# DSA value projection computed dim-major like the keys, then turned to token rows on the PE through the second DSA bank

A Trainium2 kernel in raw Bass, reviewed for correctness before it was run.

## The reference

~~~python
import math
import jax
import jax.numpy as jnp
from jax import lax
import numpy as np
D_MODEL = 2048
BATCH = 1
SEQ = 256
DEPTH = 2
N_META = 16
CHUNK = 64
Q_BLOCK = 128
NORM_EPS = 1e-6
A_HEADS = 8
A_HEAD_DIM = 128
A_Q_RANK = 512
A_KV_RANK = 256
IDX_HEADS = 16
IDX_DIM = 64
TOPK_MAX = 256
TOPK_FRAC = 4
B_HEADS = 8
B_HEAD_DIM = 128
CONV_K = 4
C_HEADS = 8
C_QK_DIM = 256
C_V_DIM = 512
ROT_BASE = 10000.0
D_FF = -(-8 * D_MODEL // (3 * 256)) * 256
A_WIDTH = A_HEADS * A_HEAD_DIM
B_WIDTH = B_HEADS * B_HEAD_DIM
HY_IN_SIZES = (A_Q_RANK, A_KV_RANK, IDX_DIM, IDX_HEADS, 3 * B_WIDTH, B_WIDTH, B_HEADS, B_HEADS)
HY_IN_COLS = sum(HY_IN_SIZES)
C_QK_WIDTH = C_HEADS * C_QK_DIM
C_V_WIDTH = C_HEADS * C_V_DIM
RET_IN_SIZES = (C_QK_WIDTH, C_QK_WIDTH, C_V_WIDTH, C_V_WIDTH)
RET_IN_COLS = sum(RET_IN_SIZES)
N_EVEN = (DEPTH + 1) // 2
N_ODD = DEPTH // 2
kernel_name = 'hybrid_dsa_gdn_retention_trunk'
def _split(x, sizes):
    out, start = [], 0
    for s in sizes:
        out.append(x[..., start:start + s])
        start += s
    return out
def _rms(x):
    xf = x.astype(jnp.float32)
    return xf * lax.rsqrt(jnp.mean(xf * xf, axis=-1, keepdims=True) + NORM_EPS)
def rmsnorm(x, gain):
    return (_rms(x) * gain.astype(jnp.float32)).astype(x.dtype)
def l2norm(x):
    xf = x.astype(jnp.float32)
    return (xf * lax.rsqrt(jnp.sum(xf * xf, axis=-1, keepdims=True) + NORM_EPS)).astype(x.dtype)
def _to_chunks(a):
    front = (-N_META) % CHUNK
    a = jnp.pad(a, [(0, 0), (front, 0)] + [(0, 0)] * (a.ndim - 2))
    b, tp = a.shape[:2]
    a = a.reshape((b, tp // CHUNK, CHUNK) + a.shape[2:])
    return jnp.moveaxis(a, 3, 1)
def _from_chunks(a, t):
    b, h, n, c, d = a.shape
    a = a.reshape(b, h, n * c, d)[:, :, n * c - t:]
    return jnp.moveaxis(a, 1, 2)
def _causal_conv(x, w):
    c = x.shape[-1]
    return lax.conv_general_dilated(
        x, w.reshape(CONV_K, 1, c).astype(x.dtype), window_strides=(1,),
        padding=[(CONV_K - 1, 0)], dimension_numbers=('NWC', 'WIO', 'NWC'),
        feature_group_count=c)
def _rotate_pairs(x, pos):
    d = x.shape[-1]
    inv = 1.0 / (ROT_BASE ** jnp.linspace(0.0, 1.0, d // 2, dtype=jnp.float32))
    ang = pos.astype(jnp.float32)[:, None] * inv[None, :]
    cos, sin = jnp.cos(ang)[:, None, :], jnp.sin(ang)[:, None, :]
    x1 = x[..., 0::2].astype(jnp.float32)
    x2 = x[..., 1::2].astype(jnp.float32)
    y = jnp.stack([x1 * cos - x2 * sin, x1 * sin + x2 * cos], axis=-1)
    return y.reshape(x.shape).astype(x.dtype)
def dsa_attention(c_q, c_kv, k_idx_raw, w_idx_raw, q_norm, w_uq, w_qidx, kv_norm, w_ukv,
                  kidx_norm, n_ctx):
    b, t, _ = c_q.shape
    cq = rmsnorm(c_q, q_norm)
    q = (cq @ w_uq).reshape(b, t, A_HEADS, A_HEAD_DIM)
    q_idx = (cq @ w_qidx).reshape(b, t, IDX_HEADS, IDX_DIM)
    kv = (rmsnorm(c_kv, kv_norm) @ w_ukv).reshape(b, t, A_HEADS, 2 * A_HEAD_DIM)
    k, v = kv[..., :A_HEAD_DIM], kv[..., A_HEAD_DIM:]
    k_idx = rmsnorm(k_idx_raw, kidx_norm).astype(jnp.float32)
    w_idx = w_idx_raw.astype(jnp.float32) * (IDX_HEADS * IDX_DIM) ** -0.5
    top_k = min(TOPK_MAX, n_ctx // TOPK_FRAC)
    scale = A_HEAD_DIM ** -0.5
    n_blk = -(-t // Q_BLOCK)
    pad = n_blk * Q_BLOCK - t
    key_pos = jnp.arange(t)
    def blocks(a):
        a = jnp.pad(a, [(0, 0), (0, pad)] + [(0, 0)] * (a.ndim - 2))
        return jnp.moveaxis(a.reshape((b, n_blk, Q_BLOCK) + a.shape[2:]), 1, 0)
    def one_block(args):
        blk, q_b, qi_b, wi_b = args
        q_pos = blk * Q_BLOCK + jnp.arange(Q_BLOCK)
        causal = key_pos[None, :] <= q_pos[:, None]
        dots = jax.nn.relu(jnp.einsum('bqhd,bsd->bqhs', qi_b.astype(jnp.float32), k_idx))
        score = jnp.einsum('bqh,bqhs->bqs', wi_b, dots)
        score = jnp.where(causal[None], score, -jnp.inf)
        _, sel = lax.top_k(score, top_k)
        valid = sel <= q_pos[None, :, None]
        k_sel = jax.vmap(lambda kk, ii: kk[ii])(k, sel)
        v_sel = jax.vmap(lambda vv, ii: vv[ii])(v, sel)
        logits = jnp.einsum('bqhd,bqkhd->bqhk', q_b, k_sel).astype(jnp.float32) * scale
        logits = jnp.where(valid[:, :, None, :], logits, -jnp.inf)
        p = jax.nn.softmax(logits, axis=-1).astype(v.dtype)
        return jnp.einsum('bqhk,bqkhd->bqhd', p, v_sel)
    out = lax.map(one_block, (jnp.arange(n_blk), blocks(q), blocks(q_idx), blocks(w_idx)))
    out = jnp.moveaxis(out, 0, 1).reshape(b, n_blk * Q_BLOCK, A_WIDTH)
    return out[:, :t]
def _chunk_gated_delta(q, k, v, beta, g):
    f32 = jnp.float32
    t = q.shape[1]
    qc, kc, vc = (_to_chunks(a.astype(f32)) for a in (q, k, v))
    bc = _to_chunks(beta[..., None])[..., 0]
    gcum = jnp.cumsum(_to_chunks(g[..., None])[..., 0], axis=-1)
    lower = jnp.tril(jnp.ones((CHUNK, CHUNK), bool))
    strict = jnp.tril(jnp.ones((CHUNK, CHUNK), bool), -1)
    decay = jnp.exp(jnp.where(lower, gcum[..., :, None] - gcum[..., None, :], -jnp.inf))
    kb = kc * bc[..., None]
    a_mat = jnp.where(strict, jnp.einsum('bhnid,bhnjd->bhnij', kb, kc) * decay, 0.0)
    eye = jnp.eye(CHUNK, dtype=f32)
    t_mat = lax.linalg.triangular_solve(eye + a_mat, jnp.broadcast_to(eye, a_mat.shape),
                                        left_side=True, lower=True, unit_diagonal=True)
    u = t_mat @ (vc * bc[..., None])
    w = t_mat @ (kb * jnp.exp(gcum)[..., None])
    qk = jnp.einsum('bhnid,bhnjd->bhnij', qc, kc) * decay
    qg = qc * jnp.exp(gcum)[..., None]
    kd = kc * jnp.exp(gcum[..., -1:] - gcum)[..., None]
    g_last = jnp.exp(gcum[..., -1])
    def step(state, xs):
        u_i, w_i, qg_i, qk_i, kd_i, gl_i = xs
        v_new = u_i - w_i @ state
        o_i = qg_i @ state + qk_i @ v_new
        state = state * gl_i[..., None, None] + jnp.swapaxes(kd_i, -1, -2) @ v_new
        return state, o_i
    b, h = qc.shape[:2]
    state0 = jnp.zeros((b, h, B_HEAD_DIM, B_HEAD_DIM), f32)
    xs = tuple(jnp.moveaxis(a, 2, 0) for a in (u, w, qg, qk, kd, g_last))
    _, o = lax.scan(step, state0, xs)
    return _from_chunks(jnp.moveaxis(o, 0, 2), t)
def gated_deltanet(qkv, z, beta_raw, a_raw, conv_w, a_log, dt_bias, o_norm):
    b, t, _ = qkv.shape
    f32 = jnp.float32
    qkv = jax.nn.silu(_causal_conv(qkv, conv_w))
    q, k, v = _split(qkv, (B_WIDTH, B_WIDTH, B_WIDTH))
    shp = (b, t, B_HEADS, B_HEAD_DIM)
    q = l2norm(q.reshape(shp)) * B_HEAD_DIM ** -0.5
    k = l2norm(k.reshape(shp))
    v = v.reshape(shp)
    beta = jax.nn.sigmoid(beta_raw.astype(f32))
    g = -jnp.exp(a_log.astype(f32)) * jax.nn.softplus(a_raw.astype(f32) + dt_bias.astype(f32))
    o = _chunk_gated_delta(q, k, v, beta, g)
    o = rmsnorm(o, o_norm) * jax.nn.silu(z.reshape(shp).astype(f32))
    return o.reshape(b, t, B_WIDTH).astype(qkv.dtype)
def _chunk_retention(q, k, v):
    f32 = jnp.float32
    t = q.shape[1]
    qc, kc, vc = (_to_chunks(a.astype(f32)) for a in (q, k, v))
    log_gamma = jnp.log(1.0 - 2.0 ** (-5.0 - jnp.arange(C_HEADS, dtype=f32)))
    pos = jnp.arange(CHUNK, dtype=f32)
    rel = pos[:, None] - pos[None, :]
    dmask = jnp.where(rel >= 0, jnp.exp(jnp.maximum(rel, 0.0)[None] * log_gamma[:, None, None]), 0.0)
    scores = jnp.einsum('bhnid,bhnjd->bhnij', qc, kc) * dmask[None, :, None]
    o_intra = scores @ vc
    q_decay = jnp.exp((pos + 1.0)[None, :] * log_gamma[:, None])
    k_decay = jnp.exp((CHUNK - 1.0 - pos)[None, :] * log_gamma[:, None])
    chunk_decay = jnp.exp(CHUNK * log_gamma)
    qd = qc * q_decay[None, :, None, :, None]
    kd = kc * k_decay[None, :, None, :, None]
    def step(r, xs):
        qd_i, kd_i, v_i = xs
        o_i = qd_i @ r
        r = r * chunk_decay[None, :, None, None] + jnp.swapaxes(kd_i, -1, -2) @ v_i
        return r, o_i
    b, h = qc.shape[:2]
    r0 = jnp.zeros((b, h, C_QK_DIM, C_V_DIM), f32)
    _, o_inter = lax.scan(step, r0, tuple(jnp.moveaxis(a, 2, 0) for a in (qd, kd, vc)))
    return _from_chunks(o_intra + jnp.moveaxis(o_inter, 0, 2), t)
def hybrid_mixer(h, w_in, q_norm, w_uq, w_qidx, kv_norm, w_ukv, kidx_norm,
                 conv_w, a_log, dt_bias, o_norm, w_out, n_ctx):
    c_q, c_kv, k_idx, w_idx, qkv, z, beta_raw, a_raw = _split(h @ w_in, HY_IN_SIZES)
    o_a = dsa_attention(c_q, c_kv, k_idx, w_idx, q_norm, w_uq, w_qidx, kv_norm, w_ukv,
                        kidx_norm, n_ctx)
    o_b = gated_deltanet(qkv, z, beta_raw, a_raw, conv_w, a_log, dt_bias, o_norm)
    return jnp.concatenate([o_a, o_b], axis=-1) @ w_out
def retention_mixer(h, w_in, w_out):
    b, t, _ = h.shape
    q, k, v, gate = _split(h @ w_in, RET_IN_SIZES)
    pos = jnp.arange(t)
    q = _rotate_pairs(q.reshape(b, t, C_HEADS, C_QK_DIM), pos)
    k = _rotate_pairs(k.reshape(b, t, C_HEADS, C_QK_DIM), pos) * C_QK_DIM ** -0.5
    o = _chunk_retention(q, k, v.reshape(b, t, C_HEADS, C_V_DIM))
    o = _rms(o).astype(h.dtype).reshape(b, t, C_V_WIDTH)
    return (jax.nn.silu(gate) * o) @ w_out
def swiglu(h, w_gate, w_up, w_down):
    return (jax.nn.silu(h @ w_gate) * (h @ w_up)) @ w_down
def setup_inputs(seed: int = 0) -> dict:
    key = jax.random.key(seed)
    keys = iter(jax.random.split(key, 32))
    f32 = jnp.float32
    def normal(shape, scale):
        return jax.random.normal(next(keys), shape, f32) * scale
    def gain(shape):
        return 1.0 + normal(shape, 0.02)
    ne, no = N_EVEN, N_ODD
    a_log = jnp.log(jax.random.uniform(next(keys), (ne, B_HEADS), f32, 1.0, 16.0))
    dt = jnp.exp(jax.random.uniform(next(keys), (ne, B_HEADS), f32,
                                    math.log(1e-3), math.log(1e-1)))
    return {
        'x': normal((BATCH, SEQ, D_MODEL), 1.0),
        'meta_tokens': normal((N_META, D_MODEL), 1.0),
        'mix_norm_pre': gain((DEPTH, D_MODEL)),
        'mix_norm_post': gain((DEPTH, D_MODEL)),
        'ffn_norm_pre': gain((DEPTH, D_MODEL)),
        'ffn_norm_post': gain((DEPTH, D_MODEL)),
        'hy_w_in': normal((ne, D_MODEL, HY_IN_COLS), D_MODEL ** -0.5),
        'dsa_q_norm': gain((ne, A_Q_RANK)),
        'dsa_w_uq': normal((ne, A_Q_RANK, A_WIDTH), A_Q_RANK ** -0.5),
        'dsa_w_qidx': normal((ne, A_Q_RANK, IDX_HEADS * IDX_DIM), A_Q_RANK ** -0.5),
        'dsa_kv_norm': gain((ne, A_KV_RANK)),
        'dsa_w_ukv': normal((ne, A_KV_RANK, 2 * A_WIDTH), A_KV_RANK ** -0.5),
        'dsa_kidx_norm': gain((ne, IDX_DIM)),
        'gdn_conv_w': normal((ne, CONV_K, 3 * B_WIDTH), CONV_K ** -0.5),
        'gdn_a_log': a_log,
        'gdn_dt_bias': dt + jnp.log(-jnp.expm1(-dt)),
        'gdn_o_norm': gain((ne, B_HEAD_DIM)),
        'hy_w_out': normal((ne, A_WIDTH + B_WIDTH, D_MODEL), (A_WIDTH + B_WIDTH) ** -0.5),
        'ret_w_in': normal((no, D_MODEL, RET_IN_COLS), D_MODEL ** -0.5),
        'ret_w_out': normal((no, C_V_WIDTH, D_MODEL), C_V_WIDTH ** -0.5),
        'ffn_w_gate': normal((DEPTH, D_MODEL, D_FF), D_MODEL ** -0.5),
        'ffn_w_up': normal((DEPTH, D_MODEL, D_FF), D_MODEL ** -0.5),
        'ffn_w_down': normal((DEPTH, D_FF, D_MODEL), D_FF ** -0.5),
    }
def reference(x, meta_tokens, mix_norm_pre, mix_norm_post, ffn_norm_pre, ffn_norm_post,
              hy_w_in, dsa_q_norm, dsa_w_uq, dsa_w_qidx, dsa_kv_norm, dsa_w_ukv, dsa_kidx_norm,
              gdn_conv_w, gdn_a_log, gdn_dt_bias, gdn_o_norm, hy_w_out,
              ret_w_in, ret_w_out, ffn_w_gate, ffn_w_up, ffn_w_down):
    b, seq, _ = x.shape
    meta = jnp.broadcast_to(meta_tokens[None].astype(x.dtype), (b, N_META, D_MODEL))
    h = jnp.concatenate([meta, x], axis=1)
    for layer in range(DEPTH):
        i = layer // 2
        u = rmsnorm(h, mix_norm_pre[layer])
        if layer % 2 == 0:
            u = hybrid_mixer(u, hy_w_in[i], dsa_q_norm[i], dsa_w_uq[i], dsa_w_qidx[i],
                             dsa_kv_norm[i], dsa_w_ukv[i], dsa_kidx_norm[i], gdn_conv_w[i],
                             gdn_a_log[i], gdn_dt_bias[i], gdn_o_norm[i], hy_w_out[i], seq)
        else:
            u = retention_mixer(u, ret_w_in[i], ret_w_out[i])
        h = h + rmsnorm(u, mix_norm_post[layer])
        u = swiglu(rmsnorm(h, ffn_norm_pre[layer]), ffn_w_gate[layer], ffn_w_up[layer],
                   ffn_w_down[layer])
        h = h + rmsnorm(u, ffn_norm_post[layer])
    return h[:, N_META:]
_drawn_inputs = setup_inputs
def setup_inputs(seed=0):
    import zlib
    import numpy as np
    out = dict(_drawn_inputs(seed))
    spreads = {}
    factors = {'ffn_norm_post': 2.968, 'dsa_kv_norm': 4.69, 'gdn_o_norm': 8.0}
    for name, (base, spread) in spreads.items():
        noise = np.random.default_rng([zlib.crc32(name.encode()), seed]).standard_normal(out[name].shape)
        drawn = base * np.exp(spread * noise) if base else spread * noise
        out[name] = jnp.asarray(drawn.astype(out[name].dtype))
    for name, factor in factors.items():
        out[name] = (out[name] * factor).astype(out[name].dtype)
    return out
~~~

## The kernel before

This version passed the check below.

Parts that the change does not touch are left out, as marked.

~~~python
from contextlib import ExitStack
import numpy as np
import concourse.bass as bass
from concourse import mybir
F32 = mybir.dt.float32
F32R = mybir.dt.float32r
ACT = mybir.ActivationFunctionType
ALU = mybir.AluOpType
AX = mybir.AxisListType
P = 128
D = 2048
META = 16
SEQ = 256
T = META + SEQ
KC = D // P
DFF = 5632
HEADS = 8
EPS = 1e-6
BLK = [(0, 128), (128, 128), (256, 16)]
ROW = [(0, 128), (128, 256), (384, 272)]
ROWS_W = 656
TOPK = 64
IDX_HEADS = 16
IDX_DIM = 64
CH = 91
NCH = 3
LP = CH * NCH
LEVELS = 7
HALF = DFF // P // 2
SUB = HALF // 2
TROW = [(0, 0, 272), (272, 128, 144), (416, 256, 16)]
RROW = [(0, 0, 256), (256, 112, 144), (400, 240, 16)]
MASKED = -1.0e30
NONCAUSAL = -3.0e38
TAKEN = -3.4e38
TAKEN_EDGE = -3.3e38
# ... lines 37 to 49 left out
LAG = 3
INDEX_Q = (12, 24, 12)
def head_at(i):
    if isinstance(i, int) and i < LAG:
        return [(8, 16, 8, 4), (14, 32, 20, 7), (18, 40, 24, 9)][i]
    return 6 * i + 6, 11 * i + 18, 6 * i + 12, 3 * i + 3
def dsa_at(a):
    if isinstance(a, int) and a > HEADS - LAG:
        return LAST_AT[f"dsa{a}"]
    return 6 * a + 22, 11 * a + 48, 6 * a + 28, 3 * a + 11
EARLY_K = [0, 1, 2, 3, 4, 8, 9, 10, 11, 12, 13, 14]
LATE_K = [5, 6, 7, 15]
EARLY_W = len(EARLY_K) * P
# ... lines 63 to 79 left out
LAST_AT, SLOT_FREE = last_table()
# ... lines 81 to 85 left out
def trunk(nc, a, out):
    ctx = ExitStack()
    st = stage_table()
    with ctx:
        def sb(name, shape, dt=F32, c=ctx):
            return c.enter_context(nc.sbuf_tensor(name, shape, dt))
        def sem(name):
            return ctx.enter_context(nc.semaphore(name))
# ... lines 94 to 100 left out
        w_hi = sb("w_hi", [P, 2, 16 * P], F32R)
        w_lo = sb("w_lo", [P, 2, 16 * P], F32R)
        gains = sb("gains", [P, 8, KC])
        ones = sb("ones", [P, P])
        ident = sb("ident", [P, P])
        sq = sb("sq", [P, 2, T])
        r_pre = sb("r_pre", [P, T])
        r_post = sb("r_post", [P, T])
        r_col = sb("r_col", [P, 3])
        sq_sum = sb("sq_sum", [P, T])
        eps_col = sb("eps_col", [P, 2])
        scratch = sb("scratch", [P, 2])
        flat = u[:, :, :].rearrange("p c t -> p (c t)")
        with ExitStack() as early:
            q_index = sb("q_index", [P, 8, T], F32, early)
        with ExitStack() as first:
            y_hi = sb("y_hi", [P, KC, T], F32R, first)
            y_lo = sb("y_lo", [P, KC, T], F32R, first)
            cq_hi = sb("cq_hi", [P, 4, T], F32R, first)
            cq_lo = sb("cq_lo", [P, 4, T], F32R, first)
            ckv_hi = sb("ckv_hi", [P, 2, 3 * P], F32R, first)
            ckv_lo = sb("ckv_lo", [P, 2, 3 * P], F32R, first)
            kidx = sb("kidx", [P, T], F32, first)
            bias = sb("bias", [P, ROWS_W], F32, first)
            lat_gain = sb("lat_gain", [P, 8], F32, first)
            widx = sb("widx", [P, 3, IDX_HEADS], F32, first)
            levels = sb("levels", [CH, LEVELS, CH], F32, first)
            upto = sb("upto", [CH, CH], F32, first)
            conv_w = sb("conv_w", [P, HEADS, 3, 4], F32, first)
            gb8 = sb("gb8", [HEADS, 2, LP], F32, first)
            gsel = sb("gsel", [HEADS, 2, LP], F32, first)
            decay8 = sb("decay8", [HEADS, 4], F32, first)
            cols = sb("cols", [CH, 4, NCH, HEADS], F32, first)
            conv_in = sb("conv_in", [P, 3, 3 + T], F32, first)
# ... lines 135 to 192 left out
        ps = ctx.enter_context(nc.psum_tensor("ps", [P, 8, 512], F32))
# ... lines 194 to 220 left out
        LA = Steps(sem("lat_act"), "squared rooted hi_q hi_kv beta_exp exp ln a_exp decayed")
        LP_ = Steps(sem("lat_pe"), "summed index_w columns")
        LV = Steps(sem("lat_dve"), "recip norm_q norm_kv lo shifted dt max abs one packed softplus nea decay "
                   "scan0 scan1 scan2 widx cols01 cols3")
        dots = sem("dots")
        relued = sem("relued")
        scored = sem("scored")
        TV = Steps(sem("top_dve"), " ".join(f"m{i} r{i}" for i in range(TOPK // 8)) + " chosen")
        causal = sem("causal")
        bias_done = sem("bias_done")
        CV = Steps(sem("conv_dve"), "t00 t01 t02 t03 t10 t11 t12 t13 t20 t21 t22 t23")
        CA = Steps(sem("conv_act"), "silu0 silu1 silu2 gate")
        DP = Steps(sem("dsa_pe"), "logits turned attended")
        DV = Steps(sem("dsa_dve"), "scored maxed recips y_lo")
        DA = Steps(sem("dsa_act"), "values exped probs turned y_hi")
        GP = Steps(sem("gdn_pe"), "sums spread scores turned tm0 "
                   + " ".join(f"y{i} z{i} zt{i}" for i in range(1, LEVELS - 1))
                   + f" y{LEVELS - 1} zt{LEVELS - 1} w v0 k0 v1 k1 v2 o2")
        GA = Steps(sem("gdn_act"), "squared ln rnorm decayed decmat tm0 "
                   + " ".join(f"y{i}" for i in range(1, LEVELS)) + " w vn0 vn1 vn2")
        GV = Steps(sem("gdn_dve"), "select kq kb arg masked mats at0 tt0 rows "
                   + " ".join(f"tm{i} tt{i}" for i in range(1, LEVELS - 1)) + f" tt{LEVELS - 1} s0 s1")
        GG = Steps(sem("gdn_pool"), " ".join(f"lev{i}" for i in range(1, LEVELS)))
        FP = Steps(sem("gate_pe"), "osum")
        FA = Steps(sem("gate_act"), "o ln rnorm y_hi")
        FV = Steps(sem("gate_dve"), "om0 om1 y_lo")
        RP = Steps(sem("ret_pe"), "vt0 vt1 vt2 vt3 scores o osum")
        RV = Steps(sem("ret_dve"), "s s2 recip gr y y_lo")
        RA = Steps(sem("ret_act"), "dmask vr0 vr1 vr2 vr3 g0 g1 osq g2 rooted g3 y_hi")
        RG = Steps(sem("ret_pool"), "q k pair sum")
# ... lines 251 to 261 left out
        FFN_W = SUB * P
        FULL = 16 * P
        HALF_W = 8 * P
# ... lines 265 to 269 left out
        def _(sp):
            sp.dma_start(gains[:], a["gains"]).then_inc(gains_in, 16)
            sp.dma_start(raw[:, 0], a["w_latent"][0]).then_inc(piece_in[0], 16)
            for i in range(4):
# ... lines 274 to 276 left out
                if i == 1:
                    sp.dma_start(raw[:, 1], a["w_latent"][1]).then_inc(piece_in[1], 16)
            sp.dma_start(ident[:], a["ident"]).then_inc(const_in, 16)
            sp.dma_start(lat_gain[:, :], a["lat_gain"]).then_inc(const_in, 16)
            sp.dma_start(levels[:], a["levels"]).then_inc(const_in, 16)
# ... lines 282 to 341 left out
        FROM = [0, 0, 0, 0, 0, META, META, META]
# ... lines 343 to 348 left out
        def _(pe):
            def mm(o, lhs, rhs, start, stop):
                return nc.tensor.matmul(o, lhs, rhs, start=start, stop=stop)
            def multiply(o, slot, w0, n, xh, xl, start=True, stop=True, before=None, behind=None, piece=None):
                for k in range(n):
                    if piece is not None and w0 + k == 8:
# ... lines 355 to 439 left out
            def from_x(stage, n_pairs, norm=None, t0=0):
                base, _, tile0 = st[stage]
                def xh(k):
                    return x_hi[:, k, t0:T]
                def xl(k):
                    return x_lo[:, k, t0:T]
                if norm is None:
                    for s in range(2):
                        open_tile(base + s, tile0 + s)
                        multiply(ps[:, s, t0:T], s, 0, KC, xh, xl, piece=base + s).then_inc(products, 1)
                else:
                    fresh_pair(base, tile0, norm, t0)
                start = 1
                if norm is not None:
# ... lines 454 to 456 left out
                    for s in range(2, 4):
                        pe.wait_ge(lo_ready, 2 * (base + s) + 1)
                        multiply(ps[:, s % 2, t0:T], s % 2, 0, KC, xh, xl, piece=base + s).then_inc(products, 1)
                with pe.Fori(start, n_pairs) as i:
                    for s in range(2):
                        open_tile(base + 2 * i + s, tile0 + 2 * i + s)
                        multiply(ps[:, s, t0:T], s, 0, KC, xh, xl, piece=base + 2 * i + s).then_inc(products, 1)
            def out_proj(stage, n_sub, n_chunks, width, src_hi, src_lo, t0, norm, ready):
                base, _, tile0 = st[stage]
# ... lines 466 to 499 left out
            def index_pair(i, slot):
                if not isinstance(i, int) or i not in (1, 2) or (i == 2 and slot >= 8):
                    return
                for c in range(2 * slot, 2 * slot + 2):
                    c += 2 * IDX_HEADS * (i - 1)
                    b, n_head = divmod(c, IDX_HEADS)
                    q0, n = BLK[b]
                    half = IDX_DIM * (n_head % 2)
                    if c >= 2:
                        pe.wait_ge(relued, c - 1)
                    mm(ps[0:n, BK_D0 + c % 2, 0:ROW[b][1]], q_index[half:half + IDX_DIM, n_head // 2, q0:q0 + n],
                       kidx[half:half + IDX_DIM, 0:ROW[b][1]], True, True).then_inc(dots, 1)
            def dsa_q(i):
                piece, _, tile, _ = dsa_at(i)
                open_tile(piece, tile)
                multiply(ps[:, 0, 0:T], 0, 0, 4, lambda k: cq_hi[:, k], lambda k: cq_lo[:, k]).then_inc(products, 1)
            def dsa_kv(i):
                piece, _, tile, _ = dsa_at(i)
                open_tile(piece + 1, tile + 1)
                multiply(ps[:, 1, 0:T], 1, 0, 2, lambda k: ckv_hi[:, k, 0:T], lambda k: ckv_lo[:, k, 0:T]
                         ).then_inc(products, 1)
                for b in range(3):
                    o = ps[:, BK_D0, b * P:(b + 1) * P]
                    for k in range(2):
                        xh, xl = ckv_hi[:, k, b * P:(b + 1) * P], ckv_lo[:, k, b * P:(b + 1) * P]
                        wh, wl = w_hi[:, 1, (2 + k) * P:(3 + k) * P], w_lo[:, 1, (2 + k) * P:(3 + k) * P]
                        mm(o, xh, wh, k == 0, False)
                        mm(o, xl, wh, False, False)
                        last = mm(o, xh, wl, False, k == 1)
                last.then_inc(products, 1)
            def dsa_logits(i):
                pe.wait_ge(drained, dsa_at(i)[2] + 2)
                pe.wait_ge(DA.sem, DA.after("values", i))
                for b, (q0, n) in enumerate(BLK):
                    keys = ROW[b][1]
                    o = ps[0:n, BK_D0, 128 * b:128 * b + keys] if b < 2 else ps[0:n, BK_D1, 0:keys]
                    last = mm(o, q_h[:, q0:q0 + n], k_h[:, 0:keys], True, True)
                last.then_inc(DP.sem, 1)
            def dsa_turn(i):
                pe.wait_ge(DA.sem, DA.after("probs", i))
                for kb, (c0, qf, nq) in enumerate(TROW):
                    k0, nk = BLK[kb]
                    for b, (q0, n) in enumerate(BLK):
                        if b >= kb:
                            c = c0 + q0 - qf
                            last = nc.tensor.transpose(ps[0:nk, BK_D0, c:c + n],
                                                       dsa_s[0:n, ROW[b][0] + k0:ROW[b][0] + k0 + nk],
                                                       ident[0:n, 0:n])
                last.then_inc(DP.sem, 1)
            def dsa_attend(i):
                pe.wait_ge(DA.sem, DA.after("turned", i))
                for kb, (c0, qf, nq) in enumerate(TROW):
                    nk = BLK[kb][1]
                    last = mm(ps[:, BK_D1, qf:qf + nq], v_h[0:nk, kb, :], p_t[0:nk, c0:c0 + nq], kb == 0, kb == 2)
                last.then_inc(DP.sem, 1)
            def dsa_end(i):
                pe.wait_ge(DV.sem, DV.after("y_lo", i))
# ... lines 557 to 625 left out
            def gdn_o(i, n):
                pe.wait_ge(GA.sem, GA.after(f"vn{n}", i))
                if n:
                    mm(ps[:, BK_0, c(n)], state[:], kq[:, 3, c(n)], True, False)
                if n < NCH - 1:
                    mm(ps[:, BK_2, 0:P], kd[:, n], v_new[:, n], True, True).then_inc(GP.sem, 1)
                last = mm(ps[:, BK_0, c(n)], v_new[:, n], qk[:, n], n == 0, True)
                if n == NCH - 1:
                    last.then_inc(GP.sem, 1)
            def mixer_body(i, g, f, d):
                if d is not None:
                    dsa_q(d)
                if f is not None:
                    out_sum(f)
                if d is not None:
                    dsa_kv(d)
                first = isinstance(i, int) and i == 1
                if not first:
                    gdn_sums(g)
                    gdn_spread(g, f)
                index_pair(i, 0)
                part(i, 0, 0, 4)
                if first:
                    gdn_sums(g)
                    columns()
                    part(i, 0, 4, 6)
                    pe.wait_ge(LV.sem, LV.after("cols01"))
                    gdn_spread(g, f)
                index_pair(i, 1)
                if not first:
                    part(i, 0, 4, 6)
                if d is not None:
                    dsa_logits(d)
# ... lines 659 to 760 left out
            def mix(n, k0, k1):
                piece, _, tile, _ = LAST_AT[f"mix{n}"]
                if k0 == 0:
                    open_tile(piece, tile)
                last = multiply(ps[:, tile % 2, 0:T], piece % 2, k0, k1 - k0, lambda k: y_hi[:, EARLY_K[k0 + k]],
                                lambda k: y_lo[:, EARLY_K[k0 + k]], k0 == 0, k1 == len(EARLY_K), piece=piece)
                if k1 == len(EARLY_K):
                    last.then_inc(products, 1)
            g = HEADS - 1
            dsa_q(5)
            out_sum(g - 1)
            dsa_kv(5)
            gdn_sums(g)
            gdn_spread(g, g - 1)
            pe.wait_ge(FV.sem, FV.after("y_lo", g - 2))
            mix(0, 0, 4)
            dsa_logits(5)
            mix(0, 4, 8)
            gdn_scores(g)
            mix(0, 8, 10)
            gdn_turn(g)
            pe.wait_ge(FV.sem, FV.after("y_lo", g - 1))
            mix(0, 10, 12)
            mix(1, 0, 3)
            gdn_tm0(g)
            mix(1, 3, 6)
            dsa_turn(5)
# ... lines 788 to 796 left out
            gdn_z(g, 2)
            mix(3, 0, 4)
            gdn_y(g, 3)
            mix(3, 4, 8)
            gdn_z(g, 3)
            mix(3, 8, 12)
            dsa_end(5)
            dsa_q(6)
            gdn_y(g, 4)
            dsa_kv(6)
            gdn_z(g, 4)
            mix(4, 0, 4)
            gdn_y(g, 5)
            mix(4, 4, 8)
            dsa_logits(6)
            gdn_z(g, 5)
            mix(4, 8, 12)
            gdn_y(g, 6)
            mix(5, 0, 4)
            gdn_z(g, 6)
            mix(5, 4, 8)
            gdn_w(g)
            mix(5, 8, 12)
            gdn_v(g, 0)
            mix(6, 0, 4)
# ... lines 822 to 826 left out
            gdn_o(g, 1)
            mix(7, 0, 4)
            dsa_attend(6)
            gdn_v(g, 2)
            mix(7, 4, 8)
            gdn_o(g, 2)
            mix(7, 8, 12)
            out_sum(g)
            dsa_end(6)
            dsa_q(7)
            dsa_kv(7)
            mix(8, 0, 4)
            dsa_logits(7)
            mix(8, 4, 12)
            mix(9, 0, 12)
            dsa_turn(7)
            mix(10, 0, 12)
            dsa_attend(7)
            for n in range(11, KC):
                mix(n, 0, 12)
            pe.wait_ge(DV.sem, DV.after("y_lo", HEADS - 1))
            pe.wait_ge(FV.sem, FV.after("y_lo", HEADS - 1))
            for b in range(4):
                piece, _, tile, _ = LAST_AT[f"late{b}"]
                for t in range(4):
                    if t % 2 == 0:
                        pe.wait_ge(lo_ready, 2 * piece + 1 + t // 2)
                    pe.wait_ge(drained, tile + t - 3)
                    multiply(ps[:, BK_0 + t, 0:T], piece % 2, 4 * t, 4, lambda k: y_hi[:, LATE_K[k]],
                             lambda k: y_lo[:, LATE_K[k]]).then_inc(products, 1)
            sum_all(1, 0)
            def ffn(layer, norm):
                t0 = FROM[norm]
                w = T - t0
                for half in range(2):
                    n = 2 * layer + half
                    from_x(f"up{n}", HALF, norm=norm if half == 0 else None, t0=t0)
                    out_proj(f"down{n}", 2, SUB, FFN_W,
                             lambda k: mid_hi[:, k * w:(k + 1) * w], lambda k: mid_lo[:, k * w:(k + 1) * w], t0,
                             norm + 1 if half else None,
                             lambda k: pe.wait_ge(mid_lo_ready, HALF * n + k + 1))
            ffn(0, 2)
            base, _, tile0 = st["ret_in"]
# ... lines 870 to 928 left out
        def _(act):
            def split_hi(nth, width, piece, signals, step=1, parts=(0, 1)):
                if 0 in parts:
                    act.wait_ge(piece_in[piece % 2], 16 * nth)
                for b, (cut, count) in enumerate(halves(width)):
# ... lines 934 to 937 left out
                    nc.scalar.activation(w_hi[:, piece % 2, cut], raw[:, piece % 2, cut],
                                         ACT.Copy).then_inc(hi_ready, count)
            def split_next(stage, i, q, per_round, width, parts=(0, 1)):
                base, sig, _ = st[stage]
# ... lines 942 to 976 left out
            def fill_x(norm, loaded, after=None):
# ... lines 978 to 1008 left out
                if not loaded:
                    after(None)
            def out_proj(stage, n_sub, width, next_width, norm, following=None, begun=False):
                tile0 = st[stage][2]
                def body(i, last):
# ... lines 1014 to 1035 left out
            def split_head(i, s, parts=(0, 1)):
                piece, sig, _, loads = head_at(i)
                w = 4 * P if s == 4 and not (isinstance(i, int) and i < LAG - 1) else FULL
                for p in parts:
# ... lines 1040 to 1046 left out
                    else:
                        act.wait_ge(products, sig + 2 * s - 3 + p)
                    nc.scalar.activation(w_hi[:, s % 2, cut], raw[:, s % 2, cut], ACT.Copy).then_inc(hi_ready, count)
            def split_dsa(i, s, width):
                piece, sig, _, loads = dsa_at(i)
# ... lines 1052 to 1074 left out
            act.wait_ge(LV.sem, LV.after("norm_q"))
            nc.scalar.activation(cq_hi[:], lat[:, 0:4], ACT.Copy).then_inc(LA.sem, 1)
            act.wait_ge(LV.sem, LV.after("norm_kv"))
            nc.scalar.activation(ckv_hi[:, :, 0:T], lat[:, 4:6], ACT.Copy).then_inc(LA.sem, 1)
            split_head(0, 3)
            split_head(0, 4)
            def take_index(t):
                act.wait_ge(products, INDEX_Q[1] + t + 1)
                act.wait_ge(drained, INDEX_Q[2] + t)
                nc.scalar.activation(q_index[:, t], ps[:, t % 2, 0:T], ACT.Copy).then_inc(drained, 1)
            act.wait_ge(LV.sem, LV.after("shifted"))
            nc.scalar.activation(gb8[:, 1, 0:T], gb8[:, 1, 0:T], ACT.Exp, scale=-1.0).then_inc(LA.sem, 1)
# ... lines 1087 to 1101 left out
            def index_pair(i, slot):
                if not isinstance(i, int) or i not in (1, 2) or (i == 2 and slot >= 8):
                    return
                for c in range(2 * slot, 2 * slot + 2):
                    c += 2 * IDX_HEADS * (i - 1)
                    b = c // IDX_HEADS
                    n, keys, at0 = BLK[b][1], ROW[b][1], T * (c % 2)
                    act.wait_ge(dots, c + 1)
                    if c >= 2:
                        act.wait_ge(scored, c - 1)
                    nc.scalar.activation(dsa_s[0:n, at0:at0 + keys], ps[0:n, BK_D0 + c % 2, 0:keys],
                                         ACT.Relu).then_inc(relued, 1)
            def silu(i, s, g):
                act.wait_ge(CV.sem, CV.after(f"t{s}3", i))
                if g is not None:
                    if s < 2:
                        act.wait_ge(GV.sem, GV.after("kq", g))
                    else:
                        act.wait_ge(GP.sem, GP.after("turned", g))
                nc.scalar.activation(qkv[:, s, 0:T], conv_acc[:, s], ACT.Silu).then_inc(CA.sem, 1)
            def gate_of(i, f):
                act.wait_ge(drained, head_at(i)[2] + 4)
                if f is not None:
                    act.wait_ge(FV.sem, FV.after("om1", f))
                nc.scalar.activation(gate[:], r_post[:], ACT.Silu).then_inc(CA.sem, 1)
            def dsa_values(i):
                act.wait_ge(products, dsa_at(i)[1] + 3)
                nc.scalar.activation(v_h[:].rearrange("p b t -> p (b t)"), ps[:, BK_D0, 0:3 * P], ACT.Copy
                                     ).then_inc(DA.sem, 1)
            def dsa_exp(i):
                act.wait_ge(DV.sem, DV.after("maxed", i))
                for b, (q0, n) in enumerate(BLK):
                    c0, keys = ROW[b]
                    last = nc.scalar.activation(dsa_s[0:n, c0:c0 + keys], dsa_s[0:n, c0:c0 + keys], ACT.Exp,
                                                bias=mx[0:n, b:b + 1], accum_out=rs[0:n, b:b + 1])
                last.then_inc(DA.sem, 1)
            def dsa_probs(i):
                act.wait_ge(DV.sem, DV.after("recips", i))
                for b, (q0, n) in enumerate(BLK):
                    c0, keys = ROW[b]
                    last = nc.scalar.activation(dsa_s[0:n, c0:c0 + keys], dsa_s[0:n, c0:c0 + keys], ACT.Copy,
                                                scale=rinv[0:n, b:b + 1])
                last.then_inc(DA.sem, 1)
            def dsa_turned(i):
                act.wait_ge(DP.sem, DP.after("turned", i))
                nc.scalar.activation(p_t[:, 0:416], ps[:, BK_D0, 0:416], ACT.Copy)
                nc.scalar.activation(p_t[0:16, 416:432], ps[0:16, BK_D0, 416:432], ACT.Copy).then_inc(DA.sem, 1)
            def dsa_y(i):
                act.wait_ge(DP.sem, DP.after("attended", i))
                apart()
                nc.scalar.activation(y_hi[:, ds1(i), :], ps[:, BK_D1, 0:T], ACT.Copy).then_inc(DA.sem, 1)
            def gdn_square(i):
                nc.scalar.activation(kq[:, 2:4, 0:T], qkv[:, 0:2, 0:T], ACT.Square).then_inc(GA.sem, 1)
# ... lines 1155 to 1176 left out
            def gdn_w(i):
                act.wait_ge(GP.sem, GP.after("w", i))
                nc.scalar.activation(wneg, ps[:, BK_1, 0:LP], ACT.Copy, scale=-1.0).then_inc(GA.sem, 1)
            def gdn_v(i, n):
                act.wait_ge(GP.sem, GP.after(f"v{n}", i))
                nc.scalar.activation(v_new[:, n], ps[0:CH, BK_3, n * P:(n + 1) * P], ACT.Copy).then_inc(GA.sem, 1)
            def out_take(i):
                act.wait_ge(GP.sem, GP.after("o2", i))
# ... lines 1185 to 1195 left out
            def out_y(i):
                act.wait_ge(FV.sem, FV.after("om1", i))
                apart()
                nc.scalar.activation(y_hi[:, ds1(i + HEADS), :], o_m, ACT.Copy).then_inc(FA.sem, 1)
            def mixer_body(i, g, f, d):
                if d is not None:
                    split_dsa(d, 1, 4 * P)
                if isinstance(i, int) and i == 1:
                    act.wait_ge(CA.sem, CA.after("silu1", 0))
                if g is not None:
                    gdn_square(g)
                if isinstance(i, int) and i == 1:
                    silu(0, 2, None)
                if d is not None:
                    split_dsa(d, 2, FULL)
                if f is not None:
                    out_ln(f)
                if g is not None:
                    gdn_ln(g)
                if f is not None:
                    out_rnorm(f)
                if g is not None:
                    gdn_rnorm(g)
                if d is not None:
                    dsa_values(d)
                if g is not None:
                    gdn_decayed(g)
                if isinstance(i, int) and i == 1:
                    act.wait_ge(LV.sem, LV.after("cols01"))
                    nc.scalar.activation(cols[:, 2], cols[:, 0], ACT.Exp).then_inc(LA.sem, 1)
# ... lines 1226 to 1291 left out
            def split_last(name, width, parts=(0, 1), second=0):
                piece = LAST_AT[name][0] + second
                for p in parts:
                    if p >= len(halves(width)):
                        continue
                    cut, count = halves(width)[p]
                    if p == 0:
                        act.wait_ge(piece_in[piece % 2], 16 * (piece // 2 + 1))
                    act.wait_ge(products, SLOT_FREE[piece - 2][p])
                    nc.scalar.activation(w_hi[:, piece % 2, cut], raw[:, piece % 2, cut], ACT.Copy
                                         ).then_inc(hi_ready, count)
            g = HEADS - 1
            split_dsa(5, 1, 4 * P)
            gdn_square(g)
            split_last("mix0", EARLY_W)
            out_ln(g - 1)
            gdn_ln(g)
            out_rnorm(g - 1)
            gdn_rnorm(g)
            dsa_values(5)
            gdn_decayed(g)
            gate_of(g, g - 1)
            out_y(g - 1)
            gdn_decmat(g)
            split_last("mix1", EARLY_W)
            dsa_exp(5)
            dsa_probs(5)
            split_last("mix2", EARLY_W)
            gdn_tm0(g)
            dsa_turned(5)
            gdn_y(g, 1)
            dsa_y(5)
            split_last("mix3", EARLY_W)
            gdn_y(g, 2)
            gdn_y(g, 3)
            split_last("dsa6", 4 * P)
            split_last("dsa6", 4 * P, second=1)
            split_last("mix4", EARLY_W, (0,))
            gdn_y(g, 4)
            split_last("mix4", EARLY_W, (1,))
            dsa_values(6)
            gdn_y(g, 5)
            split_last("mix5", EARLY_W)
            dsa_exp(6)
            gdn_y(g, 6)
            dsa_probs(6)
            split_last("mix6", EARLY_W)
            gdn_w(g)
            split_last("mix7", EARLY_W, (0,))
            gdn_v(g, 0)
            split_last("mix7", EARLY_W, (1,))
            dsa_turned(6)
            gdn_v(g, 1)
            split_last("dsa7", 4 * P)
            dsa_y(6)
            gdn_v(g, 2)
            out_take(g)
            split_last("dsa7", 4 * P, second=1)
            out_ln(g)
            out_rnorm(g)
            split_last("mix8", EARLY_W)
            dsa_values(7)
            split_last("mix9", EARLY_W)
            out_y(g)
            dsa_exp(7)
            split_last("mix10", EARLY_W)
            dsa_probs(7)
            split_last("mix11", EARLY_W)
            dsa_turned(7)
            split_last("mix12", EARLY_W)
            dsa_y(7)
            for n in range(13, KC):
                split_last(f"mix{n}", EARLY_W)
            split_last("late0", FULL)
# ... lines 1366 to 1415 left out
            def ret_y(i):
                act.wait_ge(RV.sem, RV.after("y", i))
                apart()
                nc.scalar.activation(mid_hi[:, bass.ds(i * 4 * SEQ, 4 * SEQ)],
                                     ret_sq[:].rearrange("p j t -> p (j t)"), ACT.Copy).then_inc(RA.sem, 1)
            def ret_round(i, last):
                def copy_v(j):
                    act.wait_ge(RP.sem, RP.after(f"vt{j}", i))
                    nc.scalar.activation(v_rows[:, 0:2, j * P:(j + 1) * P],
                                         ps[:, BK_D1, 0:2 * P].rearrange("p (b t) -> p b t", b=2), ACT.Copy)
# ... lines 1426 to 1467 left out
        def _(dve):
            V = nc.vector
# ... lines 1470 to 1529 left out
            def residual(norm, k0, k1):
                t0 = FROM[norm]
                dve.wait_ge(scaled, KC * (norm // 2) + k1)
                V.tensor_tensor(h[:, k0:k1, t0:T], h[:, k0:k1, t0:T], u[:, k0:k1, t0:T], ALU.add
                                ).then_inc(h_ready, k1 - k0)
            def out_proj(stage, n_sub, width, next_width, t0, add, norm, begun=False):
                _, sig, _ = st[stage]
                def body(i, last):
# ... lines 1538 to 1615 left out
            V.tensor_tensor(cq_lo[:], lat[:, 0:4], cq_hi[:], ALU.subtract)
            V.tensor_tensor(ckv_lo[:, :, 0:T], lat[:, 4:6], ckv_hi[:, :, 0:T], ALU.subtract).then_inc(LV.sem, 1)
            take_tile(0, 1)
            split_lo_part(0, 3, range(4))
# ... lines 1620 to 1691 left out
            def dsa_take_q(i):
                dve.wait_ge(products, dsa_at(i)[1] + 1)
                V.tensor_copy(q_h, ps[:, 0, 0:T]).then_inc(drained, 1)
            def dsa_take_k(i):
                dve.wait_ge(products, dsa_at(i)[1] + 2)
                V.tensor_copy(k_h, ps[:, 1, 0:T]).then_inc(drained, 1)
            def dsa_score(i):
                dve.wait_ge(DP.sem, DP.after("logits", i))
                for b, (q0, n) in enumerate(BLK):
                    c0, keys = ROW[b]
# ... lines 1702 to 1710 left out
            def dsa_recip(i):
                dve.wait_ge(DA.sem, DA.after("exped", i))
                V.reciprocal(rinv[:, 0:2], rs[:, 0:2])
                V.reciprocal(rinv[0:16, 2:3], rs[0:16, 2:3]).then_inc(DV.sem, 1)
            def dsa_y(i):
                dve.wait_ge(DA.sem, DA.after("y_hi", i))
                V.tensor_tensor(y_lo[:, ds1(i), :], ps[:, BK_D1, 0:T], y_hi[:, ds1(i), :], ALU.subtract
                                ).then_inc(DV.sem, 1)
# ... lines 1719 to 1726 left out
            def gdn_select(i):
                V.tensor_scalar(gsel[:], gb8[:], ident[0:HEADS, ds1(i)], None, ALU.mult).then_inc(GV.sem, 1)
            def gdn_kq(i):
                dve.wait_ge(GA.sem, GA.after("rnorm", i))
# ... lines 1731 to 1752 left out
            def gdn_rows(i):
                dve.wait_ge(GP.sem, GP.after("turned", i))
                V.tensor_tensor(kbg, rows(BK_2), over(cols[:, 3, :, ds1(i)], P), ALU.mult)
                V.tensor_tensor(kd, rows(BK_2), over(kd_last[:].unsqueeze(2), P), ALU.mult)
                V.tensor_tensor(vb, rows(BK_3), over(cols[:, 1, :, ds1(i)], P), ALU.mult).then_inc(GV.sem, 1)
            def gdn_tt0(i):
                dve.wait_ge(GV.sem, GV.after("mats", i))
                V.tensor_tensor(at_l, at, each(levels[:, 0]), ALU.mult).then_inc(GV.sem, 1)
                dve.wait_ge(GV.sem, GV.after("at0", i))
                V.tensor_tensor(tt, each(ident[0:CH, 0:CH]), at_l, ALU.subtract).then_inc(GV.sem, 1)
            def gdn_level(i, l):
                if l < LEVELS - 1:
# ... lines 1765 to 1781 left out
            def out_y(i):
                dve.wait_ge(FA.sem, FA.after("y_hi", i))
                V.tensor_tensor(y_lo[:, ds1(i + HEADS), :], o_m, y_hi[:, ds1(i + HEADS), :], ALU.subtract
                                ).then_inc(FV.sem, 1)
# ... lines 1786 to 2009 left out
            def ret_finish(i):
# ... lines 2011 to 2019 left out
                if isinstance(i, int) and i == HEADS - 1:
                    split_next("ret_out", 0, 0, 4, FULL)
                dve.wait_ge(RA.sem, RA.after("y_hi", i))
                V.tensor_tensor(mid_lo[:, bass.ds(i * 4 * SEQ, 4 * SEQ)], ret_sq[:].rearrange("p j t -> p (j t)"),
                                mid_hi[:, bass.ds(i * 4 * SEQ, 4 * SEQ)], ALU.subtract).then_inc(RV.sem, 1)
            def ret_round(i):
                first = isinstance(i, int) and i == 0
                for s in range(12):
# ... lines 2028 to 2048 left out
                    elif s < 8:
                        if s > 4:
                            dve.wait_ge(RP.sem, RP.after(f"vt{s - 5}", i))
                        V.tensor_tensor(v_t, tile, r_pre[:], ALU.mult).then_inc(drained, 1)
                    else:
# ... lines 2054 to 2065 left out
            ret_finish(HEADS - 1)
            out_proj("ret_out", 2, FULL, FULL, META, False, 5, begun=True)
            ffn(1, 6)
            take_r(7, r_col)
            scale(7, 0, 4)
            for k0, k1, k2 in ((0, 4, 8), (4, 8, 12), (8, 12, 14), (12, 14, 16)):
                if k1 == 12:
                    dve.wait_ge(weighed, 4)
                scale(7, k1, k2)
                residual(7, k0, k1)
            residual(7, 14, KC)
        @block.gpsimd
        def _(pool):
            G = nc.gpsimd
            G.memset(eps_col[:, 0:1], EPS)
            G.memset(eps_col[:, 1:2], 1.0)
            G.memset(scratch[:], 1.0)
            G.memset(ckv_hi[:, :, T:3 * P].bitcast(F32), 0.0)
            G.memset(ckv_lo[:, :, T:3 * P].bitcast(F32), 0.0)
            G.memset(conv_in[:, :, 0:3], 0.0)
            G.memset(qkv[:, :, T:LP], 0.0)
            G.memset(kq[:, 0:2, T:LP], 0.0)
            G.memset(gb8[:, :, T:LP], 0.0)
            G.memset(conv_acc[:, 2, 0:P], 0.0)
            G.memset(gsel[:, :, T:LP], 0.0).then_inc(cleared, 1)
            def hide_later(b):
                q0, n = BLK[b]
                acc = bias[0:n, ROW[b][0]:ROW[b][0] + ROW[b][1]]
                pool.wait_ge(scored, IDX_HEADS * (b + 1))
                G.affine_select(out=acc, in_=acc, pattern=[[-1, ROW[b][1]]], compare_op=ALU.is_ge, fill=NONCAUSAL,
                                base=q0, channel_multiplier=1).then_inc(causal, 1)
            def finish_bias(b):
                q0, n = BLK[b]
                acc = bias[0:n, ROW[b][0]:ROW[b][0] + ROW[b][1]]
                pool.wait_ge(TV.sem, TV.after("chosen", b))
                G.affine_select(out=acc, in_=acc, pattern=[[-1, ROW[b][1]]], compare_op=ALU.is_ge, fill=MASKED,
                                base=q0, channel_multiplier=1).then_inc(bias_done, 1)
            def level(i, l):
                if l == 1:
# ... lines 2105 to 2161 left out
def kernel(**inputs):
# ... lines 2163 to 2213 left out
    arrays["log_gamma"] = np.tile(log_gamma.astype(np.float32), (P, 1))
# ... lines 2215 to 2221 left out
    aps = {k: nc.dram_tensor(f"in_{k}", v.shape, mybir.dt.from_np(v.dtype), kind="ExternalInput").ap()
           for k, v in arrays.items()}
    out = nc.dram_tensor("out_t", (P, KC, SEQ), F32, kind="ExternalOutput").ap()
# ... lines 2225 to 2229 left out
~~~

## The change

The value projection of each DSA head is rebuilt to use the same form as the key projection: the weights are stationary and all 272 tokens stream through one `multiply` into `BK_D0`. ScalarE stages that result in `p_t`, the PE transposes it by token block into `BK_D1`, and ScalarE copies it into `v_h`. This replaces eighteen 128-column matmuls per head with six wider ones and three transposes. It also lets `ckv_hi` and `ckv_lo` shrink from 384 to 272 columns and drops their zero padding.

~~~diff
--- before.py
+++ after.py
@@ -117,10 +117,10 @@
             y_hi = sb("y_hi", [P, KC, T], F32R, first)
             y_lo = sb("y_lo", [P, KC, T], F32R, first)
             cq_hi = sb("cq_hi", [P, 4, T], F32R, first)
             cq_lo = sb("cq_lo", [P, 4, T], F32R, first)
-            ckv_hi = sb("ckv_hi", [P, 2, 3 * P], F32R, first)
-            ckv_lo = sb("ckv_lo", [P, 2, 3 * P], F32R, first)
+            ckv_hi = sb("ckv_hi", [P, 2, T], F32R, first)
+            ckv_lo = sb("ckv_lo", [P, 2, T], F32R, first)
             kidx = sb("kidx", [P, T], F32, first)
             bias = sb("bias", [P, ROWS_W], F32, first)
             lat_gain = sb("lat_gain", [P, 8], F32, first)
             widx = sb("widx", [P, 3, IDX_HEADS], F32, first)
@@ -229,11 +229,11 @@
         causal = sem("causal")
         bias_done = sem("bias_done")
         CV = Steps(sem("conv_dve"), "t00 t01 t02 t03 t10 t11 t12 t13 t20 t21 t22 t23")
         CA = Steps(sem("conv_act"), "silu0 silu1 silu2 gate")
-        DP = Steps(sem("dsa_pe"), "logits turned attended")
+        DP = Steps(sem("dsa_pe"), "vturned logits turned attended")
         DV = Steps(sem("dsa_dve"), "scored maxed recips y_lo")
-        DA = Steps(sem("dsa_act"), "values exped probs turned y_hi")
+        DA = Steps(sem("dsa_act"), "vt values exped probs turned y_hi")
         GP = Steps(sem("gdn_pe"), "sums spread scores turned tm0 "
                    + " ".join(f"y{i} z{i} zt{i}" for i in range(1, LEVELS - 1))
                    + f" y{LEVELS - 1} zt{LEVELS - 1} w v0 k0 v1 k1 v2 o2")
         GA = Steps(sem("gdn_act"), "squared ln rnorm decayed decmat tm0 "
@@ -517,17 +517,15 @@
                 piece, _, tile, _ = dsa_at(i)
                 open_tile(piece + 1, tile + 1)
                 multiply(ps[:, 1, 0:T], 1, 0, 2, lambda k: ckv_hi[:, k, 0:T], lambda k: ckv_lo[:, k, 0:T]
                          ).then_inc(products, 1)
-                for b in range(3):
-                    o = ps[:, BK_D0, b * P:(b + 1) * P]
-                    for k in range(2):
-                        xh, xl = ckv_hi[:, k, b * P:(b + 1) * P], ckv_lo[:, k, b * P:(b + 1) * P]
-                        wh, wl = w_hi[:, 1, (2 + k) * P:(3 + k) * P], w_lo[:, 1, (2 + k) * P:(3 + k) * P]
-                        mm(o, xh, wh, k == 0, False)
-                        mm(o, xl, wh, False, False)
-                        last = mm(o, xh, wl, False, k == 1)
-                last.then_inc(products, 1)
+                multiply(ps[:, BK_D0, 0:T], 1, 2, 2, lambda k: ckv_hi[:, k, 0:T], lambda k: ckv_lo[:, k, 0:T]
+                         ).then_inc(products, 1)
+            def dsa_vturn(i):
+                pe.wait_ge(DA.sem, DA.after("vt", i))
+                for b, (q0, n) in enumerate(BLK):
+                    last = nc.tensor.transpose(ps[0:n, BK_D1, b * P:(b + 1) * P], p_t[:, q0:q0 + n], ident[:])
+                last.then_inc(DP.sem, 1)
             def dsa_logits(i):
                 pe.wait_ge(drained, dsa_at(i)[2] + 2)
                 pe.wait_ge(DA.sem, DA.after("values", i))
                 for b, (q0, n) in enumerate(BLK):
@@ -642,8 +640,10 @@
                 first = isinstance(i, int) and i == 1
                 if not first:
                     gdn_sums(g)
                     gdn_spread(g, f)
+                if d is not None:
+                    dsa_vturn(d)
                 index_pair(i, 0)
                 part(i, 0, 0, 4)
                 if first:
                     gdn_sums(g)
@@ -771,8 +771,9 @@
             out_sum(g - 1)
             dsa_kv(5)
             gdn_sums(g)
             gdn_spread(g, g - 1)
+            dsa_vturn(5)
             pe.wait_ge(FV.sem, FV.after("y_lo", g - 2))
             mix(0, 0, 4)
             dsa_logits(5)
             mix(0, 4, 8)
@@ -805,8 +806,9 @@
             gdn_y(g, 4)
             dsa_kv(6)
             gdn_z(g, 4)
             mix(4, 0, 4)
+            dsa_vturn(6)
             gdn_y(g, 5)
             mix(4, 4, 8)
             dsa_logits(6)
             gdn_z(g, 5)
@@ -835,10 +837,12 @@
             dsa_end(6)
             dsa_q(7)
             dsa_kv(7)
             mix(8, 0, 4)
+            dsa_vturn(7)
+            mix(8, 4, 8)
             dsa_logits(7)
-            mix(8, 4, 12)
+            mix(8, 8, 12)
             mix(9, 0, 12)
             dsa_turn(7)
             mix(10, 0, 12)
             dsa_attend(7)
@@ -1123,11 +1127,14 @@
                 act.wait_ge(drained, head_at(i)[2] + 4)
                 if f is not None:
                     act.wait_ge(FV.sem, FV.after("om1", f))
                 nc.scalar.activation(gate[:], r_post[:], ACT.Silu).then_inc(CA.sem, 1)
+            def dsa_vt(i):
+                act.wait_ge(products, dsa_at(i)[1] + 3)
+                nc.scalar.activation(p_t[:, 0:T], ps[:, BK_D0, 0:T], ACT.Copy).then_inc(DA.sem, 1)
             def dsa_values(i):
-                act.wait_ge(products, dsa_at(i)[1] + 3)
-                nc.scalar.activation(v_h[:].rearrange("p b t -> p (b t)"), ps[:, BK_D0, 0:3 * P], ACT.Copy
+                act.wait_ge(DP.sem, DP.after("vturned", i))
+                nc.scalar.activation(v_h[:].rearrange("p b t -> p (b t)"), ps[:, BK_D1, 0:3 * P], ACT.Copy
                                      ).then_inc(DA.sem, 1)
             def dsa_exp(i):
                 act.wait_ge(DV.sem, DV.after("maxed", i))
                 for b, (q0, n) in enumerate(BLK):
@@ -1209,8 +1216,10 @@
                 if d is not None:
                     split_dsa(d, 2, FULL)
                 if f is not None:
                     out_ln(f)
+                if d is not None:
+                    dsa_vt(d)
                 if g is not None:
                     gdn_ln(g)
                 if f is not None:
                     out_rnorm(f)
@@ -1304,8 +1313,9 @@
             split_dsa(5, 1, 4 * P)
             gdn_square(g)
             split_last("mix0", EARLY_W)
             out_ln(g - 1)
+            dsa_vt(5)
             gdn_ln(g)
             out_rnorm(g - 1)
             gdn_rnorm(g)
             dsa_values(5)
@@ -1327,8 +1337,9 @@
             split_last("dsa6", 4 * P)
             split_last("dsa6", 4 * P, second=1)
             split_last("mix4", EARLY_W, (0,))
             gdn_y(g, 4)
+            dsa_vt(6)
             split_last("mix4", EARLY_W, (1,))
             dsa_values(6)
             gdn_y(g, 5)
             split_last("mix5", EARLY_W)
@@ -1349,8 +1360,9 @@
             split_last("dsa7", 4 * P, second=1)
             out_ln(g)
             out_rnorm(g)
             split_last("mix8", EARLY_W)
+            dsa_vt(7)
             dsa_values(7)
             split_last("mix9", EARLY_W)
             out_y(g)
             dsa_exp(7)
@@ -2079,10 +2091,8 @@
             G = nc.gpsimd
             G.memset(eps_col[:, 0:1], EPS)
             G.memset(eps_col[:, 1:2], 1.0)
             G.memset(scratch[:], 1.0)
-            G.memset(ckv_hi[:, :, T:3 * P].bitcast(F32), 0.0)
-            G.memset(ckv_lo[:, :, T:3 * P].bitcast(F32), 0.0)
             G.memset(conv_in[:, :, 0:3], 0.0)
             G.memset(qkv[:, :, T:LP], 0.0)
             G.memset(kq[:, 0:2, T:LP], 0.0)
             G.memset(gb8[:, :, T:LP], 0.0)
~~~

## The check

The check is the build for the chip, then a run in the instruction-level simulator with its race detector on. The run must end, and the outputs must be finite and agree with the reference within bounds. The ways it can end:

A. it passes
B. a data race: two accesses to the same memory (SBUF, PSUM or DRAM) that nothing orders, a PSUM bank conflict among them
C. a semaphore race: a wait that different increments can meet, or an increment or clear that is not ordered with a wait and can change what the wait sees
D. deadlock or hang: instructions wait on each other for ever, whether the build finds the cycle, the simulator stops, or the run times out
E. NaN or inf turns up in an output or on the way
F. wrong values: finite, but they differ from the reference by more than the check allows
G. a read of memory that was never written or still holds another tile's data, or an access out of bounds
H. the build refuses the kernel: no space, an operand or instruction that the hardware rules do not allow, or a check of the builder such as low-precision accumulation
I. the chip stops the program with an error

## The review, before the run

**Coverage of `BK_D1` (highest risk).** The old code multiplied three full 128-token blocks, with zeros memset into `ckv_hi[:, :, T:3 * P]` and `ckv_lo`. All of `ps[:, BK_D0, 0:3 * P]` was therefore written before the copy.

`dsa_vturn` instead writes `ps[0:n, BK_D1, b * P:(b + 1) * P]` with n from `BLK`, which is 128, 128 and 16. For b = 2 only partitions 0..15 of columns 256..383 are written. `dsa_values` still copies `ps[:, BK_D1, 0:3 * P]`, so it reads partitions 16..127 of those 128 columns.

Could an earlier instruction have filled them before head 0?
- `index_pair` writes columns 0:128 and 0:256 on 128 partitions, and 0:272 on 16 partitions only.
- `dsa_logits` writes `ps[0:n, BK_D1, 0:keys]` on 16 partitions.
- `dsa_attend` writes columns 0:272, but only after the first copy.
- Retention uses `BK_D1` later still.

No visible writer reaches columns 272..383 on partitions 16..127.

The values are harmless to the result, because `dsa_attend` reads only `v_h[0:nk, kb, :]` with nk = 16 for the last block. The read itself still touches never-written PSUM, which the simulator holds as NaN.

The surrounding code avoids exactly this. `dsa_turned` splits off `p_t[0:16, 416:432]`, and `dsa_recip` splits off `rinv[0:16, 2:3]`. The retention copy takes `v_rows[:, 0:2, ...]`. The analogous split is missing here.

**`p_t` reuse.** `dsa_vt(i)` overwrites what `dsa_attend(i-1)` read. It waits for `products` at `dsa_at(i)[1] + 3`, issued later on the PE than that attend. `dsa_turned(i)` waits for "turned", which follows `dsa_vturn(i)` on the PE. Safe.

**`v_h`.** It is rewritten after "vturned" of head i, which follows attend of head i-1 in PE order. Safe.

**`BK_D0`.** The V product lands there after attend i-1 has waited for "turned". `dsa_logits` waits for "values", which ScalarE issues after vt. Safe.

**`BK_D1` ordering.** The previous DVE read is closed by `dsa_end`, which waits for `y_lo`; it is visible before `dsa_q(6)` and `dsa_q(7)`. The index relus precede vt(0) on ScalarE. Logits of head i overwrites the bank only after "values". No GDN step can be using this bank, because the index pairs occupy it in between GDN work.

**Semaphore counts.** DP has four names and four increments per head: vturned, logits, turned, attended. DA has six names and six increments, in issue order. `products` still gains three per head, so `SLOT_FREE` and the tables hold.

**Deadlock.** In the body, vt needs only the V product, which the PE issues before `gdn_spread`. `values` now waits behind the spread. The spread's needs were already satisfiable with ScalarE stopped at `gdn_decayed`, directly after `values`.

For head 6, `mix(4, 0, 4)` needs only the first half of its weights, split before vt(6). For head 7, both halves of mix8 are split before vt(7). The hidden DVE tail order leaves a small doubt: `values(7)` now waits behind `mix(8, 0, 4)`, so the low split of mix8 must not sit behind `out_y(g)`.

**Shapes and numerics.** `multiply(..., 1, 2, 2, ...)` uses weight chunks 2 and 3, as before. It gives V transposed as [128, 272]. Each transpose takes a [128, n] slice with the full identity and gives [n, 128], which is correct. The three hi/lo terms remain and fp32 transposes move values. The dtype of `p_t` is not shown, but fp32 fits its use. Splitting mix(8) at 8 keeps its start, stop and half-weight wait.

**Storage.** No visible reader still uses the removed `ckv` columns.

**Least trusted:** the full-partition copy in `dsa_values`. The doubt that remains is whether the simulator names it as an unwritten read or as NaN.

A 13%, B 4%, C 1%, D 5%, E 30%, F 2%, G 43%, H 1%, I 1%

Forecast: G.

## The result

The version read memory that it had not written, or went out of bounds.

~~~text
RuntimeError: Attempt to read data for psum tensor ps (id: 1) accessed memory that's partially uninitialized
~~~

## The repair

A later version passed the same check. Against the failing version:

~~~diff
--- before.py
+++ after.py
@@ -1127,20 +1127,20 @@
                 act.wait_ge(drained, head_at(i)[2] + 4)
                 if f is not None:
                     act.wait_ge(FV.sem, FV.after("om1", f))
                 nc.scalar.activation(gate[:], r_post[:], ACT.Silu).then_inc(CA.sem, 1)
             def dsa_vt(i):
                 act.wait_ge(products, dsa_at(i)[1] + 3)
                 nc.scalar.activation(p_t[:, 0:T], ps[:, BK_D0, 0:T], ACT.Copy).then_inc(DA.sem, 1)
             def dsa_values(i):
                 act.wait_ge(DP.sem, DP.after("vturned", i))
-                nc.scalar.activation(v_h[:].rearrange("p b t -> p (b t)"), ps[:, BK_D1, 0:3 * P], ACT.Copy
-                                     ).then_inc(DA.sem, 1)
+                nc.scalar.activation(v_h[:, 0:2].rearrange("p b t -> p (b t)"), ps[:, BK_D1, 0:2 * P], ACT.Copy)
+                nc.scalar.activation(v_h[0:16, 2], ps[0:16, BK_D1, 2 * P:3 * P], ACT.Copy).then_inc(DA.sem, 1)
             def dsa_exp(i):
                 act.wait_ge(DV.sem, DV.after("maxed", i))
                 for b, (q0, n) in enumerate(BLK):
                     c0, keys = ROW[b]
                     last = nc.scalar.activation(dsa_s[0:n, c0:c0 + keys], dsa_s[0:n, c0:c0 + keys], ACT.Exp,
                                                 bias=mx[0:n, b:b + 1], accum_out=rs[0:n, b:b + 1])
                 last.then_inc(DA.sem, 1)
             def dsa_probs(i):
                 act.wait_ge(DV.sem, DV.after("recips", i))
~~~

## Why

**The fault.** `dsa_vturn` and `dsa_values` disagree about how much of `BK_D1` holds data. The PE turns V by token block:

`last = nc.tensor.transpose(ps[0:n, BK_D1, b * P:(b + 1) * P], p_t[:, q0:q0 + n], ident[:])`

`BLK` is `[(0, 128), (128, 128), (256, 16)]`. The first two transposes fill 128 partitions of columns 0..127 and 128..255. The third has n = 16 and fills partitions 0..15 of columns 256..383. ScalarE then reads a full rectangle:

`nc.scalar.activation(v_h[:].rearrange("p b t -> p (b t)"), ps[:, BK_D1, 0:3 * P], ACT.Copy`

That is 128 × 384 elements, while the three transposes wrote 128 × 256 + 16 × 128. The remaining 112 × 128 elements, on partitions 16..127 of columns 256..383, are not written by this head's transposes.

**Earlier writers do not fill the gap.**
- `index_pair` writes `ps[0:n, BK_D0 + c % 2, 0:ROW[b][1]]`. On 128 partitions it reaches at most column 255. For block 2 it reaches column 271, but only on 16 partitions.
- `dsa_logits` uses 16 partitions of `BK_D1`, and within a head it comes after the copy.
- `dsa_attend` writes `qf:qf + nq`, at most columns 0..271. Within a head it also comes after the copy.

Even in later heads, the printed code leaves columns 272..383 on partitions 16..127 without a writer.

**How the message arises.** The copy waits for "vturned", so the data it needs is ready; ordering is not the issue. Part of its source had been written and part had not. That matches "psum tensor ps (id: 1) accessed memory that's partially uninitialized".

**Why the old form passed.** The old code used the token block as the stationary operand. `ckv_hi` and `ckv_lo` were 3 * P wide, with columns T..383 set to zero, so block 2 had 128 rows and `ps[:, BK_D0, 0:3 * P]` was written in full. The change narrowed those buffers to T and turned only 16 real rows. The copy kept its old shape; only its bank and the wait before it changed.

**The repair.** It replaces the one copy by two:

`nc.scalar.activation(v_h[:, 0:2].rearrange("p b t -> p (b t)"), ps[:, BK_D1, 0:2 * P], ACT.Copy)`

`nc.scalar.activation(v_h[0:16, 2], ps[0:16, BK_D1, 2 * P:3 * P], ACT.Copy).then_inc(DA.sem, 1)`

Together they read exactly what the transposes wrote. This is a cure rather than a silencing, because no unwritten element is read or copied any more. Rows 16..127 of `v_h[:, 2]` are no longer written by this copy. `dsa_attend` reads `v_h[0:nk, kb, :]` with nk = 16 there, so it does not need them. Only the second copy carries `then_inc`, so "values" still counts one per head and the six-step `DA` list stays right.

Every changed line of the repair belongs to this fault. The new order of steps, the added `vturned` and `vt` names, the smaller `ckv` buffers and the split of `mix(8, ...)` were left as they were, and the repaired version passed with them.

**Not settled.** The message names neither the bank, the instruction nor the head. The bank constants and some PE lines are not printed. That the copy is the reader follows from the shapes and from the repair changing nothing else. That the first DSA head trips it is likely, but no run shows it.

## On a chip

By the printed code it would probably do no harm: the stray elements land in `v_h[16:128, 2]`, and `dsa_attend` reads only `v_h[0:16, 2]`. The Trainium skill, page "PSUM — Partial Sum Buffer", says that PSUM keeps what earlier kernels left and reads 0.0 in the first kernel of a fresh process, so such a read yields stale or zero data and no error is described for it. No chip run is shown.

## The review in hindsight

The forecast was right and named the failing copy. The deciding step was to set n = 16 from `BLK` against the 128 partitions of `ps[:, BK_D1, 0:3 * P]`, and then to ask whether any earlier writer reached columns 272..383 on partitions 16..127. Comparing with `dsa_turned`, which handles its 16-row block separately, pointed to the form the repair took.

Two points could be tighter. The review rules out `dsa_logits` as a writer before head 0 by its 16 partitions, which is right; that bullet could also have noted, as the `BK_D1` ordering paragraph does, that within a head it follows "values".

It also closes the `BK_D1` ordering with "No GDN step can be using this bank, because the index pairs occupy it in between GDN work". That is an inference from scheduling, not a line that fixes the bank numbers. The repaired version's pass shows that no conflict was found there, though not which banks the GDN steps use.

The 30% on NaN was a hedge between two ways of reporting the same read. The review stated that the copied values never reach the result, and that already spoke against a NaN in the output, though outcome E also covers a NaN on the way.

## What to carry to other kernels

When zero padding is removed from a producer, recompute the written rectangle of its output and compare it with every consumer's slice, partitions as well as columns. Where the writer stops at the real rows of a ragged last block, here 16 out of 128, check that the copy of that block stops there too or that something else writes the rest. That the surplus values are never used does not save the kernel in this check, because the simulator refused the read itself.
